# Separate semaphores for the expert row-number handshake, and a different Pool placeholder instruction ahead of the scatter and gather-back DMAs

A Trainium2 kernel in raw Bass, reviewed for correctness before it was run.

## The reference

~~~python
import jax
import jax.numpy as jnp
from jax import lax
import numpy as np
D_MODEL = 1024
BATCH = 1
SEQ = 256
DEPTH = 2
CHUNK = 64
N_MIXERS = 2
RMS_EPS = 1e-6
SWA_WINDOW = 128
SWA_CHUNKS = SWA_WINDOW // CHUNK
A_HEADS = 16
A_KV_HEADS = 4
A_GROUP = A_HEADS // A_KV_HEADS
A_HEAD_DIM = 64
A_Q_DIM = A_HEADS * A_HEAD_DIM
A_KV_DIM = A_KV_HEADS * A_HEAD_DIM
A_QKV_DIM = A_Q_DIM + 2 * A_KV_DIM
B_QK_HEADS = 8
B_V_HEADS = 16
B_HEAD_DIM = 128
B_QK_DIM = B_QK_HEADS * B_HEAD_DIM
B_V_DIM = B_V_HEADS * B_HEAD_DIM
B_CONV_DIM = 2 * B_QK_DIM + B_V_DIM
B_IN_DIM = B_CONV_DIM + B_V_DIM + 2 * B_V_HEADS
CONV_WIDTH = 4
D_FF_DENSE = 2816
N_EXPERTS = 8
TOP_K = 2
D_FF_EXPERT = 3584
kernel_name = 'hybrid_swa_sink_gdn_moe_trunk'
def rmsnorm(x, g):
    xf = x.astype(jnp.float32)
    y = xf * lax.rsqrt(jnp.mean(xf * xf, axis=-1, keepdims=True) + RMS_EPS)
    return (y * g.astype(jnp.float32)).astype(x.dtype)
def l2norm(x):
    return x * lax.rsqrt(jnp.sum(x * x, axis=-1, keepdims=True) + RMS_EPS)
def alibi_slopes():
    return jnp.exp2(-8.0 * jnp.arange(1, A_HEADS + 1, dtype=jnp.float32) / A_HEADS)
def chunk_band(t, nc):
    pad = [(0, 0)] * t.ndim
    parts = []
    for back in range(SWA_CHUNKS - 1, -1, -1):
        pad[1] = (back, 0)
        parts.append(jnp.pad(t, pad)[:, :nc])
    return jnp.concatenate(parts, axis=2)
def swa_sink_attention(h, w_qkv, b_qkv, sinks, w_o):
    bsz, seq, _ = h.shape
    nc = seq // CHUNK
    kb_len = SWA_CHUNKS * CHUNK
    qkv = h @ w_qkv + b_qkv
    q, k, v = jnp.split(qkv, [A_Q_DIM, A_Q_DIM + A_KV_DIM], axis=-1)
    q = q.reshape(bsz, nc, CHUNK, A_KV_HEADS, A_GROUP, A_HEAD_DIM)
    k = k.reshape(bsz, nc, CHUNK, A_KV_HEADS, A_HEAD_DIM)
    v = v.reshape(bsz, nc, CHUNK, A_KV_HEADS, A_HEAD_DIM)
    k_band = chunk_band(k, nc)
    v_band = chunk_band(v, nc)
    scores = jnp.einsum('bnqhgd,bnkhd->bhgnqk', q, k_band).astype(jnp.float32) * (A_HEAD_DIM ** -0.5)
    qi = jnp.arange(CHUNK)[:, None]
    kj = jnp.arange(kb_len)[None, :]
    dist = jnp.abs(qi + (SWA_CHUNKS - 1) * CHUNK - kj).astype(jnp.float32)
    slopes = alibi_slopes().reshape(A_KV_HEADS, A_GROUP, 1, 1, 1)
    scores = scores - slopes * dist
    key_chunk = jnp.arange(nc)[:, None] + kj // CHUNK - (SWA_CHUNKS - 1)
    valid = (key_chunk >= 0)[:, None, :]
    scores = jnp.where(valid, scores, -jnp.inf)
    sink = sinks.astype(jnp.float32).reshape(A_KV_HEADS, A_GROUP, 1, 1, 1)
    m = jnp.maximum(jnp.max(scores, axis=-1, keepdims=True), sink)
    p = jnp.exp(scores - m)
    probs = p / (jnp.sum(p, axis=-1, keepdims=True) + jnp.exp(sink - m))
    out = jnp.einsum('bhgnqk,bnkhd->bnqhgd', probs.astype(v.dtype), v_band)
    return out.reshape(bsz, seq, A_Q_DIM) @ w_o
def causal_depthwise_conv(x, w):
    k_w, ch = w.shape
    return lax.conv_general_dilated(x, w[:, None, :], window_strides=(1,), padding=[(k_w - 1, 0)],
                                    dimension_numbers=('NWC', 'WIO', 'NWC'), feature_group_count=ch)
def chunk_gated_delta_rule(q, k, v, beta, g):
    bsz, seq, nh, dk = q.shape
    dv = v.shape[-1]
    nc = seq // CHUNK
    def to_chunks(t):
        return t.reshape(bsz, nc, CHUNK, nh, -1).transpose(0, 3, 1, 2, 4)
    q, k, v = to_chunks(q), to_chunks(k), to_chunks(v)
    beta = beta.reshape(bsz, nc, CHUNK, nh).transpose(0, 3, 1, 2)
    gc = jnp.cumsum(g.reshape(bsz, nc, CHUNK, nh).transpose(0, 3, 1, 2), axis=-1)
    causal = jnp.tril(jnp.ones((CHUNK, CHUNK), dtype=bool))
    strict = jnp.tril(jnp.ones((CHUNK, CHUNK), dtype=bool), k=-1)
    decay = jnp.exp(jnp.where(causal, gc[..., :, None] - gc[..., None, :], -jnp.inf))
    k_beta = k * beta[..., None]
    a_low = jnp.where(strict, jnp.einsum('bhnid,bhnjd->bhnij', k_beta, k) * decay, 0.0)
    eye = jnp.eye(CHUNK, dtype=q.dtype)
    t_inv = lax.linalg.triangular_solve(eye + a_low, jnp.broadcast_to(eye, a_low.shape),
                                        left_side=True, lower=True, unit_diagonal=True)
    u = t_inv @ (v * beta[..., None])
    w = t_inv @ (k_beta * jnp.exp(gc)[..., None])
    attn_intra = jnp.einsum('bhnid,bhnjd->bhnij', q, k) * decay
    q_dec = q * jnp.exp(gc)[..., None]
    g_last = gc[..., -1]
    k_tail = k * jnp.exp(g_last[..., None] - gc)[..., None]
    def step(state, inp):
        q_n, u_n, w_n, a_n, kt_n, gl_n = inp
        v_new = u_n - w_n @ state
        o_n = q_n @ state + a_n @ v_new
        state = state * jnp.exp(gl_n)[..., None, None] + jnp.swapaxes(kt_n, -1, -2) @ v_new
        return state, o_n
    xs = tuple(jnp.moveaxis(t, 2, 0) for t in (q_dec, u, w, attn_intra, k_tail, g_last))
    state0 = jnp.zeros((bsz, nh, dk, dv), dtype=q.dtype)
    _, o = lax.scan(step, state0, xs)
    return o.transpose(1, 0, 3, 2, 4).reshape(bsz, seq, nh, dv)
def gated_deltanet(h, w_in, conv_w, a_log, dt_bias, norm_g, w_o):
    bsz, seq, _ = h.shape
    proj = h @ w_in
    qkv, z, b, a = jnp.split(proj, [B_CONV_DIM, B_CONV_DIM + B_V_DIM, B_CONV_DIM + B_V_DIM + B_V_HEADS], axis=-1)
    qkv = jax.nn.silu(causal_depthwise_conv(qkv, conv_w)).astype(jnp.float32)
    q, k, v = jnp.split(qkv, [B_QK_DIM, 2 * B_QK_DIM], axis=-1)
    rep = B_V_HEADS // B_QK_HEADS
    q = jnp.repeat(l2norm(q.reshape(bsz, seq, B_QK_HEADS, B_HEAD_DIM)) * (B_HEAD_DIM ** -0.5), rep, axis=2)
    k = jnp.repeat(l2norm(k.reshape(bsz, seq, B_QK_HEADS, B_HEAD_DIM)), rep, axis=2)
    v = v.reshape(bsz, seq, B_V_HEADS, B_HEAD_DIM)
    beta = jax.nn.sigmoid(b.astype(jnp.float32))
    g = -jnp.exp(a_log.astype(jnp.float32)) * jax.nn.softplus(a.astype(jnp.float32) + dt_bias.astype(jnp.float32))
    o = chunk_gated_delta_rule(q, k, v, beta, g)
    o = o * lax.rsqrt(jnp.mean(o * o, axis=-1, keepdims=True) + RMS_EPS) * norm_g.astype(jnp.float32)
    o = o * jax.nn.silu(z.astype(jnp.float32).reshape(bsz, seq, B_V_HEADS, B_HEAD_DIM))
    return o.reshape(bsz, seq, B_V_DIM).astype(h.dtype) @ w_o
def swiglu(h, w_gate, w_up, w_down):
    return (jax.nn.silu(h @ w_gate) * (h @ w_up)) @ w_down
def moe_swiglu(h, w_router, w_gate, w_up, w_down):
    bsz, seq, dm = h.shape
    t = h.reshape(-1, dm)
    logits = (t @ w_router).astype(jnp.float32)
    top_v, top_i = lax.top_k(logits, TOP_K)
    gates = jax.nn.softmax(top_v, axis=-1)
    comb = jnp.sum(jax.nn.one_hot(top_i, N_EXPERTS, dtype=jnp.float32) * gates[..., None], axis=1)
    comb = comb.astype(t.dtype)
    out = jnp.zeros_like(t)
    for e in range(N_EXPERTS):
        out = out + comb[:, e:e + 1] * swiglu(t, w_gate[e], w_up[e], w_down[e])
    return out.reshape(bsz, seq, dm)
def setup_inputs(seed: int = 0) -> dict:
    key = jax.random.key(seed)
    ks = jax.random.split(key, 24)
    n_a = (DEPTH + 1) // 2
    n_b = DEPTH // 2
    f32 = jnp.float32
    def w(k, shape, fan_in):
        return jax.random.normal(k, shape, f32) * (fan_in ** -0.5)
    dt = jnp.exp(jax.random.uniform(ks[9], (n_b, B_V_HEADS), f32, np.log(1e-3), np.log(1e-1)))
    return {
        'x': jax.random.normal(ks[0], (BATCH, SEQ, D_MODEL), f32),
        'norm_g': 1.0 + 0.02 * jax.random.normal(ks[1], (DEPTH, 2, D_MODEL), f32),
        'final_norm_g': 1.0 + 0.02 * jax.random.normal(ks[2], (D_MODEL,), f32),
        'attn_w_qkv': w(ks[3], (n_a, D_MODEL, A_QKV_DIM), D_MODEL),
        'attn_b_qkv': 0.02 * jax.random.normal(ks[4], (n_a, A_QKV_DIM), f32),
        'attn_sinks': 0.5 * jax.random.normal(ks[5], (n_a, A_HEADS), f32),
        'attn_w_o': w(ks[6], (n_a, A_Q_DIM, D_MODEL), A_Q_DIM),
        'dn_w_in': w(ks[7], (n_b, D_MODEL, B_IN_DIM), D_MODEL),
        'dn_conv_w': w(ks[8], (n_b, CONV_WIDTH, B_CONV_DIM), CONV_WIDTH),
        'dn_a_log': jnp.log(jax.random.uniform(ks[10], (n_b, B_V_HEADS), f32, 1.0, 16.0)),
        'dn_dt_bias': dt + jnp.log(-jnp.expm1(-dt)),
        'dn_norm_g': 1.0 + 0.02 * jax.random.normal(ks[11], (n_b, B_HEAD_DIM), f32),
        'dn_w_o': w(ks[12], (n_b, B_V_DIM, D_MODEL), B_V_DIM),
        'ffn_w_gate': w(ks[13], (n_a, D_MODEL, D_FF_DENSE), D_MODEL),
        'ffn_w_up': w(ks[14], (n_a, D_MODEL, D_FF_DENSE), D_MODEL),
        'ffn_w_down': w(ks[15], (n_a, D_FF_DENSE, D_MODEL), D_FF_DENSE),
        'moe_w_router': w(ks[16], (n_b, D_MODEL, N_EXPERTS), D_MODEL),
        'moe_w_gate': w(ks[17], (n_b, N_EXPERTS, D_MODEL, D_FF_EXPERT), D_MODEL),
        'moe_w_up': w(ks[18], (n_b, N_EXPERTS, D_MODEL, D_FF_EXPERT), D_MODEL),
        'moe_w_down': w(ks[19], (n_b, N_EXPERTS, D_FF_EXPERT, D_MODEL), D_FF_EXPERT),
    }
def reference(x, norm_g, final_norm_g, attn_w_qkv, attn_b_qkv, attn_sinks, attn_w_o,
              dn_w_in, dn_conv_w, dn_a_log, dn_dt_bias, dn_norm_g, dn_w_o,
              ffn_w_gate, ffn_w_up, ffn_w_down,
              moe_w_router, moe_w_gate, moe_w_up, moe_w_down):
    for i in range(DEPTH):
        j = i // N_MIXERS
        h = rmsnorm(x, norm_g[i, 0])
        if i % N_MIXERS == 0:
            x = x + swa_sink_attention(h, attn_w_qkv[j], attn_b_qkv[j], attn_sinks[j], attn_w_o[j])
        else:
            x = x + gated_deltanet(h, dn_w_in[j], dn_conv_w[j], dn_a_log[j], dn_dt_bias[j], dn_norm_g[j], dn_w_o[j])
        h = rmsnorm(x, norm_g[i, 1])
        f = i // 2
        if i % 2 == 0:
            x = x + swiglu(h, ffn_w_gate[f], ffn_w_up[f], ffn_w_down[f])
        else:
            x = x + moe_swiglu(h, moe_w_router[f], moe_w_gate[f], moe_w_up[f], moe_w_down[f])
    return rmsnorm(x, final_norm_g)
_drawn_inputs = setup_inputs
def setup_inputs(seed=0):
    import zlib
    import numpy as np
    out = dict(_drawn_inputs(seed))
    spreads = {}
    factors = {}
    for name, (base, spread) in spreads.items():
        noise = np.random.default_rng([zlib.crc32(name.encode()), seed]).standard_normal(out[name].shape)
        drawn = base * np.exp(spread * noise) if base else spread * noise
        out[name] = jnp.asarray(drawn.astype(out[name].dtype))
    for name, factor in factors.items():
        out[name] = (out[name] * factor).astype(out[name].dtype)
    return out
~~~

## The kernel before

This version failed with a data race:

~~~text
PsumBankConflict: PSUM bank conflict (core 0): DVE READ(bank6) and the earlier PE WRITE(bank6) both use PSUM bank 6, partitions 0-31, and nothing orders them: the earlier instruction is PE instruction #3983 and engine DVE is only synchronized with PE instructions through #3981. Two engines may not access one 2048-byte PSUM bank within the same 32-partition quadrant at the same time, reads included and whether or not their bytes overlap (here partitions 0-127 on PE and 0-127 on DVE): the bank is one single-ported RAM per partition and the hardware does not arbitrate. On trn2 the NEFF runs to completion and NRT reports TRAINIUM_NC_ERROR_TYPE_PSUM_COLLISION (NRT_EXEC_COMPLETED_WITH_ERR, code 1004), a colliding read can return corrupted data and a colliding Activation or DVE write is mostly dropped; measured for every pairing of a PE write, an Activation read or write and a DVE read or write in one block, clean across quadrants and across banks. Order the two with a semaphore wait, or put them on different banks. (neuron-cc's scheduler fences such pairs, in a pass concourse does not run; Tile serializes the accesses to each PSUM bank.)
Prior Instruction I-8606 :  PE Matmult out=[dt.float32@bank6_set:[[512, 128], [1, 17]]] in=[dt.float32@rowno_110_set+17:[[34, 128], [1, 17]], dt.float32@sel_107_set+128:[[256, 128], [1, 128]]] start_tensor_calc=False stop_tensor_calc=True tile_size=(128, 128) tile_position=(0, 0)  update:S[rows_psum]++1
[cut]
~~~

Parts that the change does not touch are left out, as marked.

~~~python
from contextlib import ExitStack
import numpy as np
import concourse.bass as bass
from concourse import mybir
ALU = mybir.AluOpType
ACT = mybir.ActivationFunctionType
F32 = mybir.dt.float32
F32R = mybir.dt.float32r
I32 = mybir.dt.int32
U32 = mybir.dt.uint32
AX_X = mybir.AxisListType.X
P = 128
SEQ = 256
TB = SEQ // P
D = 1024
KT = D // P
EPS = 1e-6
CHUNK = 64
NCH = SEQ // CHUNK
HEADS, KV_HEADS, HD = 16, 4, 64
QKV = (HEADS + 2 * KV_HEADS) * HD
PAIRS = HEADS // 2
DFF = 2816
QK_DIM, V_DIM, BH = 1024, 2048, 128
LEVELS = 7
VH = 16
GROUPS = 4
GH = VH // GROUPS
IN_DIM = 2 * QK_DIM + 2 * V_DIM + 2 * VH
NE = 8
FFE = 3584
ECH = 4
TURNS = 2 * NE
BIG = 1e30
PANEL = 2048
RAW, SPLIT = 6, 3
TABLE = {}
# ... lines 38 to 61 left out
def trunk(nc, x, norm_g, final_norm_g, w_qkv, b_qkv, sinks, w_o, w_in, conv_w, a_log, dt_bias, dn_norm_g,
          dn_w_o, f_gate, f_up, f_down, w_router, e_gate, e_up, e_down, tab, ali, out):
    sems = {}
    psum = [nc.alloc_psum_tensor(f"bank{n}", [P, 512], F32) for n in range(8)]
    bank = [b[:, :] for b in psum]
    base = (nc.sbuf_base + 63) // 64 * 64
    KB = 1024
# ... lines 69 to 75 left out
    X = at("X", TB * D, 112)[:, :].rearrange("p (b d) -> p b d", b=TB)
    tabs = at("tabs", 10 * P, 120)
    par = at("par", 964, 128)
    S = at("S", GH * BH, 131.875)[:, :].rearrange("p (h d) -> p h d", h=GH)
# ... lines 80 to 107 left out
    A = eight("A", 56)
    EB, T = eight("EB", 60), eight("T", 60)
    E, TT = eight("E", 64), eight("TT", 64)
# ... lines 111 to 123 left out
    rowno = at("rowno", TB * (TURNS + 1), W0 + 30)[:, :].rearrange("p (b e) -> p b e", b=TB)
    rowcol = at("rowcol", 4, W0 + 30.25)
    dump = at("dump", 2, W0 + 30.375)
    next_rows = at("next_rows", 1, W0 + 30.4375, I32)
    scatter_rows = at("scatter_rows", 1, W0 + 30.5, I32)
    y_rows = nc.dram_tensor("y_rows", [2 * SEQ + P, D], F32).ap()
# ... lines 130 to 146 left out
    ms, rs = small(2), small(2)
    halfneg = small(8)
    sink8 = small(8)
    mx, nm, es, ssum, rsum = ([att[:, (w * NCH + n) * 8:(w * NCH + n + 1) * 8] for n in range(NCH)] for w in range(5))
# ... lines 151 to 175 left out
    with ExitStack() as ctx:
        def sem(name):
            if name not in sems:
                sems[name] = ctx.enter_context(nc.semaphore(name))
# ... lines 180 to 194 left out
        QKV_COLS = (2 * 512, 0, 512)
        for n0 in QKV_COLS:
            wide(w_qkv, n0)
        P_WO = len(panels)
        for c in range(4):
            rows(w_o, c * 256)
        P_FFN = len(panels)
        FCH = DFF // 256
# ... lines 203 to 208 left out
        P_IN = len(panels)
        PROJ, WO = {}, {}
# ... lines 211 to 222 left out
        LIST = []
# ... lines 224 to 232 left out
        P_MOE = len(panels)
        EP = FFE // 256 * 3
        assert EP % RAW == 0 and EP % SPLIT == 0
        HEAD = 8
        B_MOE = P_MOE + HEAD
# ... lines 238 to 251 left out
        FILLED = ((2, 3, 4, 5, 6, 7, 7, 8, 9, 10, 11, 12, 12, 12), (2, 3, 4, 5, 6, 8, 9, 10, 11, 12, 13, 14, 15, 16),
                  (2, 3, 4, 5, 6, 8, 9, 10, 11, 12, 13, 14, 15, 16), (0, 0, 1, 2, 3, 4, 4, 4, 4, 4, 4, 4, 4, 4))
        AHEAD = ((4, 5, 6, 6, 7, 7, 8, 8, 9, 9), (4, 5, 6, 7, 8, 8, 9, 9, 10, 11), (4, 5, 6, 7, 8, 8, 9, 9, 10, 11),
                 (3, 3, 4, 4, 4, 4, 4, 4, 4, 4))
        LAST_BANKS = (6, 7, 0, 1)
# ... lines 257 to 365 left out
        def _(pool):
            pool.memset(halfneg, -0.5).then_inc(sem("pool_const"), 1)
            pool.wait_ge(sem("pool_const"), 1)
            def rsqrt(dst, src, n, asked, count, scale):
                pool.wait_ge(sem(asked), count)
                pool.tensor_scalar(src, src, scale, EPS, ALU.mult, ALU.add).then_inc(sem("mean_ready"), 1)
                powers[0] += 1
                pool.wait_ge(sem("mean_ready"), powers[0])
                pool.tensor_tensor(dst, src, halfneg[:, 0:n], ALU.pow).then_inc(sem("rs_ready"), 1)
            powers = [0]
            def spread_g(g):
# ... lines 377 to 391 left out
            pool.wait_ge(sem("pool_const"), 2)
            for n in range(4):
                pool.dma_start(y_rows[n * P:(n + 1) * P, :], zeros[:, :]).then_inc(sem("y_stored"), 16)
            pool.wait_ge(sem("gate_dve"), 2)
            pool.wait_ge(tab_loaded, 16)
            spread_g(0)
            pool.wait_ge(sem("y_stored"), 64)
            def scaled(g, src0, dst, fac):
                for b in range(TB):
                    s_ = qk[:, 4 * b + src0:4 * b + src0 + 2, :].unsqueeze(2).broadcast_to([P, 2, 2, P])
                    f_ = fac[:, b * VH + g * GH:b * VH + g * GH + GH].rearrange("p (k r) -> p k r", r=2)
                    f_ = f_.unsqueeze(3).broadcast_to([P, 2, 2, P])
                    d_ = dst[:, 4 * b:4 * b + 4, :].rearrange("p (k r) f -> p k r f", r=2)
                    i = pool.tensor_tensor(d_, s_, f_, ALU.mult)
                i.then_inc(sem("scaled"), 1)
            def even_columns(g, lv):
                if lv >= 3:
                    pool.wait_ge(sem("P_psum"), (g * (LEVELS - 1) + lv - 2) * 2)
                pool.tensor_copy(of_blocks(Ac[lv % 2], lv, None), of_blocks(A, lv, 0)).then_inc(sem("Ac_ready"), 1)
            for g in range(GROUPS):
                rsqrt(r8, ss8, 8, "qk_sums", g + 1, 1.0)
                pool.wait_ge(sem("decay_ready"), g + 1)
                for b in range(TB):
                    be = beta[:, b * VH + g * GH:b * VH + g * GH + GH].unsqueeze(2).broadcast_to([P, GH, P])
                    i = pool.tensor_tensor(EB[:, 4 * b:4 * b + 4, :], E[:, 4 * b:4 * b + 4, :], be, ALU.mult)
                i.then_inc(sem("EB_ready"), 1)
                pool.wait_ge(sem("qkn_ready"), g + 1)
                scaled(g, 0, qdec, egc)
                pool.wait_ge(sem("EB_ready"), g + 1)
                pool.tensor_tensor(E, E, tb_("tri").unsqueeze(1).broadcast_to([P, 8, P]), ALU.mult).then_inc(sem("masked"), 1)
                pool.wait_ge(sem("A_ready"), g + 1)
                even_columns(g, 1)
                even_columns(g, 2)
                scaled(g, 2, kbe, ebeta)
                scaled(g, 2, ktail, etail)
                for lv in range(3, LEVELS - 1):
                    even_columns(g, lv)
                pool.wait_ge(sem("z_ready"), g + 1)
                for b in range(TB):
                    z_ = group_part(g)[:, b, :].rearrange("p (h d) -> p h d", h=GH)
                    i = pool.tensor_tensor(z_, z_, ngain[:, :].unsqueeze(1).broadcast_to([P, GH, BH]), ALU.mult)
                i.then_inc(sem("zg_ready"), 1)
                if g + 1 < GROUPS:
                    pool.wait_ge(sem("dTT_psum"), 2 * (LEVELS - 1) * (g + 1))
                    spread_g(g + 1)
                for b in range(TB):
                    rsqrt(r8[:, 4 * b:4 * b + 4], ss8[:, 4 * b:4 * b + 4], 4, "sq_ready", 2 * g + 1 + b, 1.0 / BH)
            rsqrt(rs, ms, 2, "ms_ready", 4, 1.0 / D)
            def body(it, last):
                pool.wait_ge(sem("yrow_ready"), it + 1)
                pool.wait_ge(sem("scatter_rows_ready"), it + 1)
                pool.memset(rowcol[:, 3:4], 0.0)
                pool.indirect_dma_start(y_rows, bass.IndirectOffsetOnAxis(ap=scatter_rows[:, :].bitcast(U32), axis=0), yrow[:, :], None)\
                    .then_inc(sem("y_stored"), 16)
            pool.wait_ge(sem("npass_ready"), 1)
            final = last_turn(pool)
            with pool.Fori(0, final) as it:
                body(it, False)
            body(final, True)
            pool.wait_ge(sem("y_stored"), final * 16 + 80)
            pool.memset(rowcol[:, 3:4], 0.0)
            pool.dma_start(chosen, y_rows[0:2 * SEQ, :].rearrange("(k b p) d -> p k b d", b=TB, p=P)).then_inc(sem("chosen_loaded"), 16)
            rsqrt(rs, ms, 2, "ms_ready", 5, 1.0 / D)
        @block.scalar
        def _(act):
            chain = [0]
            def link(i):
                chain[0] += 1
                i.then_inc(sem("act_chain"), 1)
                act.wait_ge(sem("act_chain"), chain[0])
            def hi(n, v):
                act.wait_ge(landed[n % RAW], 16 * (v // RAW + 1))
                if v >= SPLIT:
                    act.wait_ge(panel_used, v - SPLIT + 1)
                if v == 0:
                    act.copy(whi[:, PANEL // 2:PANEL], raw[:, PANEL // 2:PANEL]).then_inc(hi_ready, 1)
                    return
                act.copy(slot(whi, n, SPLIT), slot(raw, n, RAW)).then_inc(hi_ready, 1)
            hi_panels = Split(hi)
            def split_hi(norm):
                for j in range(4):
                    act.wait_ge(sem("hT_psum"), 4 * norm + j + 1)
                    for k in range(2 * j, 2 * j + 2):
                        i = act.activation(xhi[:, k * SEQ:(k + 1) * SEQ], bank[j][:, k % 2 * SEQ:(k % 2 + 1) * SEQ],
                                           ACT.Copy, scale=gcol[:, norm * KT + k:norm * KT + k + 1])
                    i.then_inc(sem("xhi_ready"), 1)
            def sum_squares():
                for b in range(TB):
                    i = act.activation(squares[:, b, :], X[:, b, :], ACT.Square, accum_out=ms[:, b:b + 1])
                i.then_inc(sem("ms_ready"), 1)
            act.wait_ge(sem("warm_ready"), 1)
            act.activation(sa[:, 0:1], sa[:, 0:1], ACT.Square)
            act.wait_ge(sem("gcol_ready"), 1)
            split_hi(0)
            act.wait_ge(sem("first_half_landed"), 16)
            act.copy(whi[:, 0:PANEL // 2], raw[:, 0:PANEL // 2]).then_inc(sem("first_half_hi"), 1)
            hi_panels.upto(1)
            act.wait_ge(x_late, 16)
            act.wait_ge(x_loaded, 16)
            sum_squares()
            hi_panels.upto(3)
            act.wait_ge(sem("qkv_ready"), 1)
            act.copy(vsh[HD:P, 0, :], qkv[0:HD, 0, QKV - 256:])
            act.copy(vsh[0:HD, 1, :], qkv[HD:P, 0, QKV - 256:])
            act.copy(vsh[HD:P, 1, :], qkv[0:HD, 1, QKV - 256:]).then_inc(sem("vsh_ready"), 1)
            hi_panels.upto(4)
            def heads_sb(f0, f1, step):
                for f in range(f0, f1, step):
                    act.wait_ge(sem("head_psum"), f + 1)
                    act.copy(head_dst(f), head_src(f)).then_inc(sem("head_sb"), 1)
            heads_sb(0, 2, 1)
            hi_panels.upto(P_WO)
# ... lines 504 to 761 left out
        def _(dve):
# ... lines 763 to 800 left out
            dve.memset(vsh[0:HD, 0, :], 0.0).then_inc(sem("pads_ready"), 1)
            dve.wait_ge(sem("rows_psum"), 1)
            dve.tensor_copy(convw, bank[4][:, 4 * KT:4 * KT + P])
            dve.tensor_copy(gcol, bank[4][:, 0:4 * KT]).then_inc(sem("gcol_ready"), 1)
# ... lines 805 to 1069 left out
            def hidden(u, used, wide_):
                dve.wait_ge(sem("esil_ready"), u + 1)
                dve.wait_ge(panel_used, used)
                for h in range(2 if wide_ else 1):
                    s_ = slice(h * 512, (h + 1) * 512)
                    i = dve.tensor_tensor(ehid[:, s_], bank[2 + h], esil[:, s_], ALU.mult)
                i.then_inc(sem("ehid_ready"), 1)
            def hidden_lo(u, wide_):
                dve.wait_ge(sem("ehhi_ready"), u + 1)
                for h in range(2 if wide_ else 1):
                    s_ = slice(h * 512, (h + 1) * 512)
                    i = dve.tensor_tensor(ehlo[:, s_], bank[6 + h], ehhi[:, s_].bitcast(F32), ALU.subtract)
                i.then_inc(sem("ehlo_ready"), 1)
            def select(turn):
                for b in range(TB):
                    i = dve.tensor_scalar(sel[:, b, :], tb_("iota"), pos[:, b, bass.ds(turn, 1)], None, ALU.is_equal)
                i.then_inc(sem("sel_ready"), 1)
            def gathered_lo(done):
                for h in range(2):
                    dve.wait_ge(sem("gxhi_ready"), done + (h + 1))
                    s_ = slice(h * 512, (h + 1) * 512)
                    dve.tensor_tensor(xlo[:, s_], bank[6 + h], xhi[:, s_].bitcast(F32), ALU.subtract)\
                        .then_inc(sem("gxlo_ready"), 1)
            def add_chosen():
                dve.wait_ge(sem("chosen_loaded"), 16)
                for k in range(2):
                    for b in range(TB):
                        i = dve.scalar_tensor_tensor(out=X[:, b, :], in0=chosen[:, k, b, :], scalar=gt[:, 2 * k + b:2 * k + b + 1],
                                                     in1=X[:, b, :], op0=ALU.mult, op1=ALU.add)
                    link(i)
            def body(it, last):
                def lo_upto(i0, i1):
                    for i in range(i0, i1):
                        elo(B_MOE + i, it)
                def used(i):
                    return it * EP + (B_MOE + i)
                lo_upto(0, 3)
                hidden_lo(it * ECH, True)
                lo_upto(3, 4)
                lo_upto(4, 11)
                hidden(it * ECH + 1, used(D0), True)
                lo_upto(11, 12)
                lo_upto(12, 15)
                hidden_lo(it * ECH + 1, True)
                lo_upto(15, 20)
                if not last:
                    select(it + 1)
                lo_upto(20, 23)
                hidden(it * ECH + 2, used(D1), True)
                if not last:
                    dve.wait_ge(sem("y_stored"), it * 16 + 80)
                    dve.wait_ge(sem("rows_read"), it + 1)
                    dve.tensor_copy(scatter_rows[:, :], next_rows[:, :]).then_inc(sem("scatter_rows_ready"), 1)
                    dve.wait_ge(sem("scatter_rows_ready"), it + 2)
                    next_turn_rows(it + 1, it + 2).then_inc(sem("rows_read"), 1)
                lo_upto(23, 27)
                hidden_lo(it * ECH + 2, True)
                lo_upto(27, 31)
                hidden(it * ECH + 3, used(D2), False)
                if last:
                    add_chosen()
                    lo_upto(31, D3_LAST + 2)
                    hidden_lo(it * ECH + 3, False)
                    return
                gathered_lo(it * 2 + 2)
                lo_upto(31, 35)
                hidden_lo(it * ECH + 3, False)
                lo_upto(35, EP)
                hidden(it * ECH + 4, used(D3), True)
            def next_turn_rows(turn, count):
                dve.wait_ge(sem("rows_psum"), count)
                e_ = bank[6][:, bass.ds(turn + 1, 1)]
                link(dve.tensor_scalar(dump[:, 1:2], e_, 0.0, dump[:, 0:1], ALU.is_equal, ALU.mult))
                return dve.scalar_tensor_tensor(out=next_rows[:, :], in0=e_, scalar=-1.0, in1=dump[:, 1:2], op0=ALU.add, op1=ALU.add)
            dve.wait_ge(sem("gates_psum"), 4)
            for b in range(TB):
                i = dve.tensor_copy(lg[:, b * NE:(b + 1) * NE], bank[6 + b][:, 0:NE])
            link(i)
            topu = topi.bitcast(U32)
            for b in range(TB):
                i = dve.max(top[:, b * NE:(b + 1) * NE], lg[:, b * NE:(b + 1) * NE])
            link(i)
            for b in range(TB):
                i = dve.max_index(topu[:, b * NE:(b + 1) * NE], top[:, b * NE:(b + 1) * NE], lg[:, b * NE:(b + 1) * NE])
            link(i)
            link(dve.tensor_copy(tmp8, topu))
            t3 = top.rearrange("p (b e) -> p b e", b=TB)
            i3 = tmp8.rearrange("p (b e) -> p b e", b=TB)
            for b in range(TB):
                dve.tensor_scalar(oh1[:, b * NE:(b + 1) * NE], tb_("iota")[:, 0:NE], i3[:, b, 0:1], None, ALU.is_equal)
                i = dve.tensor_scalar(oh2[:, b * NE:(b + 1) * NE], tb_("iota")[:, 0:NE], i3[:, b, 1:2], None, ALU.is_equal)
            link(i)
            msk = own[:, 0:TB * NE]
            dve.tensor_tensor(earlier[:, NE:2 * NE], oh1[:, 0:NE], oh2[:, 0:NE], ALU.add)
            link(dve.tensor_tensor(msk, oh1, oh2, ALU.add))
            dve.tensor_tensor(earlier[:, 2 * NE:], own[:, 0:NE], own[:, NE:2 * NE], ALU.add).then_inc(sem("masks_ready"), 1)
            link(dve.tensor_tensor(e2[:, 0:2], t3[:, :, 1], t3[:, :, 0], ALU.subtract))
            dve.tensor_tensor(e2[:, 0:2], e2[:, 0:2], rs, ALU.mult).then_inc(sem("route_dve"), 1)
            h2_low(0)
            dve.wait_ge(sem("gates_psum"), 5)
            by_block = lambda t: t.rearrange("p (b e) -> p b e", b=TB)
            dve.tensor_reduce(cnt, bank[0][:, 2 * NE:3 * NE], AX_X, ALU.max)
            link(dve.tensor_tensor(pos[:, :, 0:NE], by_block(bank[0][:, 0:TB * NE]), by_block(msk), ALU.mult))
            link(dve.tensor_scalar(pos[:, :, 0:NE], pos[:, :, 0:NE], -1.0, None, ALU.add))
            select(0)
            h2_low(1)
            dve.tensor_scalar(pos[:, :, NE:TURNS], pos[:, :, 0:NE], -float(P), None, ALU.add)
            dve.tensor_scalar(pos[:, :, TURNS:], pos[:, :, 0:1], -float(2 * P), None, ALU.add)
            link(dve.tensor_scalar(cnt, cnt, float(P) + 0.5, 1.0, ALU.is_gt, ALU.mult))
            link(dve.tensor_copy(npass[:, :], cnt))
            dve.tensor_copy(cnt, cnt).then_inc(sem("npass_ready"), 1)
            elo(P_MOE, 0)
            gathered_lo(0)
            elo(P_MOE + 1, 0)
            elo(P_MOE + 2, 0)
            link(dve.tensor_reduce(rowcol[:, 2:3], tb_("tri"), AX_X, ALU.add))
            for b in range(TB):
                i = dve.tensor_scalar(rowcol[:, b:b + 1], rowcol[:, 2:3], -1.0, 129.0 + b * P, ALU.mult, ALU.add)
            link(i)
            for b in range(TB):
                dve.tensor_copy(rowno[:, b, 0:1], rowcol[:, b:b + 1])
                i = dve.tensor_scalar(rowno[:, b, 1:NE + 1], oh2[:, b * NE:(b + 1) * NE], float(SEQ), rowcol[:, b:b + 1], ALU.mult, ALU.add)
            link(i)
            link(dve.tensor_copy(rowno[:, :, NE + 1:], rowno[:, :, 1:NE + 1]))
            dve.tensor_scalar(dump[:, 0:1], rowcol[:, 2:3], -1.0, P + 2.0 * SEQ + 1.0, ALU.mult, ALU.add)
            link(dve.tensor_scalar(scatter_rows[:, :], rowcol[:, 2:3], -1.0, P + 2.0 * SEQ, ALU.mult, ALU.add))
            dve.tensor_copy(dump[:, 1:2], dump[:, 0:1]).then_inc(sem("scatter_rows_ready"), 1)
            dve.wait_ge(sem("route_act"), 1)
            link(dve.tensor_scalar(gt[:, 0:2], e2[:, 0:2], 1.0, None, ALU.add))
            link(dve.reciprocal(gt[:, 0:2], gt[:, 0:2]))
            link(dve.tensor_tensor(gt[:, 2:4], gt[:, 0:2], e2[:, 0:2], ALU.mult))
            for b in range(TB):
                s_ = slice(b * NE, (b + 1) * NE)
                i = dve.tensor_scalar(cmb[:, b, 1:NE + 1], oh1[:, s_], gt[:, b:b + 1], None, ALU.mult)
            link(i)
            for b in range(TB):
                s_ = slice(b * NE, (b + 1) * NE)
                i = dve.scalar_tensor_tensor(out=cmb[:, b, 1:NE + 1], in0=oh2[:, s_], scalar=gt[:, 2 + b:3 + b], in1=cmb[:, b, 1:NE + 1],
                                             op0=ALU.mult, op1=ALU.add)
            link(i)
            dve.tensor_copy(cmb[:, :, NE + 1:], cmb[:, :, 1:NE + 1])
            link(dve.tensor_copy(cmb[:, :, 0:1], cmb[:, :, NE:NE + 1]))
            for i in range(3, HEAD - 1):
                elo(P_MOE + i, 0)
            next_turn_rows(0, 1).then_inc(sem("rows_read"), 1)
            elo(P_MOE + HEAD - 1, 0)
            hidden(0, B_MOE, True)
            dve.wait_ge(sem("npass_ready"), 1)
            final = last_turn(dve)
            with dve.Fori(0, final) as it:
                body(it, False)
            body(final, True)
            for h in range(2):
                s_ = slice(h * 512, (h + 1) * 512)
                dve.wait_ge(sem("last_yhi_ready"), h + 1)
                dve.tensor_tensor(ylo[:, s_], bank[4 + h], yhi[:, s_].bitcast(F32), ALU.subtract).then_inc(sem("last_ylo_ready"), 1)
            for h in range(2):
                for b in range(TB):
                    dve.wait_ge(sem("last_comb_psum"), 2 * h + b + 1)
                    s_ = X[:, b, h * 512:(h + 1) * 512]
                    dve.scalar_tensor_tensor(out=s_, in0=bank[LAST_BANKS[2 * h + b]], scalar=cmb[:, b, NE:NE + 1], in1=s_,
                                             op0=ALU.mult, op1=ALU.add).then_inc(sem("last_added"), 1)
            dve.wait_ge(sem("last_added"), 4)
            link(dve.tensor_tensor_reduce(H3[:, 1, :], X[:, 1, :], X[:, 1, :], 1.0, 0.0, ALU.mult, ALU.add, ms[:, 1:2]))
            dve.wait_ge(sem("last_square_ready"), 1)
            dve.tensor_copy(ms[:, 1:2], ms[:, 1:2]).then_inc(sem("ms_ready"), 1)
            dve.wait_ge(gain_loaded, 32)
            dve.wait_ge(sem("rs_ready"), 5 + 3 * GROUPS)
            for b in range(TB):
                dve.scalar_tensor_tensor(out=H3[:, b, :], in0=X[:, b, :], scalar=rs[:, b:b + 1], in1=gain3[:, :],
                                         op0=ALU.mult, op1=ALU.mult).then_inc(sem("h_ready"), 1)
        @block.tensor
        def _(pe):
            def triple(ps, lhs_hi, lhs_lo, n, cols, start, stop):
                wh, wl = slot(whi, n, SPLIT)[:, cols], slot(wlo, n, SPLIT)[:, cols]
                pe.matmul(ps, lhs_hi, wh, start=start, stop=False)
                pe.matmul(ps, lhs_hi, wl, start=False, stop=False)
                return pe.matmul(ps, lhs_lo, wh, start=False, stop=stop)
            def xT(k, b):
                s_ = slice(k * SEQ + b * P, k * SEQ + (b + 1) * P)
                return xhi[:, s_], xlo[:, s_]
            def use(n):
                pe.wait_ge(lo_ready, n + 1)
            def first_panel(outs):
                for k0 in (0, 2):
                    pe.wait_ge(*((lo_ready, 1) if k0 else (sem("first_half_lo"), 1)))
                    pe.wait_ge(sem("xlo_ready"), k0 // 2 + 1)
                    for b in range(TB):
                        for k in (k0, k0 + 1):
                            i = triple(outs[b], *xT(k, b), 0, slice(k * 512, (k + 1) * 512), k == 0, False)
                i.then_inc(panel_used, 1)
                return 1
            def wide_panel(n, half, outs):
                if n == 0:
                    return first_panel(outs)
                use(n)
# ... lines 1266 to 1303 left out
            def transposed(h_, norm):
                for j in range(4):
# ... lines 1306 to 1314 left out
                    i.then_inc(sem("hT_psum"), 1)
            def keep_clock(count, o_):
                for _ in range(count):
                    pe.matmul(o_, spare[:, 0:P], spare[:, :], start=True, stop=True)
            pe.wait_ge(sem("spare_ready"), 1)
# ... lines 1320 to 1322 left out
            pe.transpose(bank[4][:, 0:4 * KT], grow[:, :], ident[0:4 * KT, 0:4 * KT])
            pe.transpose(bank[4][:, 4 * KT:4 * KT + P], cwrow[:, :], ident).then_inc(sem("rows_psum"), 1)
            transposed(X, 0)
            keep_clock(12, bank[7])
# ... lines 1327 to 1649 left out
            transposed(X, 3)
            pe.wait_ge(sem("router_ready"), 1)
            for k in range(KT):
                if k % 2 == 0:
                    pe.wait_ge(sem("hTf_ready"), k // 2 + 1)
                for b in range(TB):
                    i = pe.matmul(bank[6 + b][:, 0:NE], hTf[:, k, b * P:(b + 1) * P], wr[:, k * NE:(k + 1) * NE],
                                  start=k == 0, stop=k == KT - 1)
            i.then_inc(sem("gates_psum"), 1)
            keep_clock(13, bank[1])
            pe.wait_ge(sem("masks_ready"), 1)
            pe.matmul(bank[0][:, 0:3 * NE], tb_("tri"), own, start=True, stop=False)
            pe.matmul(bank[0][:, 0:3 * NE], tb_("ones"), earlier, start=False, stop=True).then_inc(sem("gates_psum"), 1)
            keep_clock(8, bank[1])
            pe.wait_ge(sem("h2lo_ready"), TB)
            def gxT(k):
                return xhi[:, k * P:(k + 1) * P], xlo[:, k * P:(k + 1) * P]
            def gate_up(n0, done, first, end):
                for j in range(first, end):
                    m, i = divmod(j, 4)
                    n = n0 + j
                    pe.wait_ge(lo_ready, done * EP + (n + 1))
                    for k in range(2):
                        kt = 2 * i + k
                        for h in range(2):
                            at_ = k * 1024 + h * 512
                            last = triple(bank[2 * m + h], *gxT(kt), n, slice(at_, at_ + 512), kt == 0, kt == KT - 1)
                    last.then_inc(panel_used, 1)
            def gate_up_half(n0, done, first, end):
                for j in range(first, end):
                    m, i = divmod(j, 2)
                    n = n0 + j
                    pe.wait_ge(lo_ready, done * EP + (n + 1))
                    for k in range(4):
                        kt = 4 * i + k
                        last = triple(bank[2 * m], *gxT(kt), n, slice(k * 512, (k + 1) * 512), kt == 0, kt == KT - 1)
                    last.then_inc(panel_used, 1)
            def down(n0, done, u, m0, m1, first, last):
                pe.wait_ge(sem("ehlo_ready"), u + 1)
                for m in range(m0, m1):
                    n = n0 + m
                    pe.wait_ge(lo_ready, done * EP + (n + 1))
                    for k in range(2):
                        s_ = slice((2 * m + k) * P, (2 * m + k + 1) * P)
                        for h in range(2):
                            i = triple(bank[4 + h], ehhi[:, s_], ehlo[:, s_], n, slice(k * 1024 + h * 512, k * 1024 + (h + 1) * 512),
                                       first and m == 0 and k == 0, last and m == m1 - 1 and k == 1)
                    i.then_inc(panel_used, 1)
            def row_numbers():
                for b in range(TB):
                    i = pe.matmul(bank[6][:, 0:TURNS + 1], sel[:, b, :].bitcast(F32), rowno[:, b, :], start=b == 0, stop=b == TB - 1)
                i.then_inc(sem("rows_psum"), 1)
            def hidden_T(u, wide_):
                pe.wait_ge(sem("ehid_ready"), u + 1)
                for k in range(8 if wide_ else 4):
                    i = pe.transpose(bank[6 + k // 4][:, k % 4 * P:(k % 4 + 1) * P], ehid[:, k * P:(k + 1) * P], ident)
                i.then_inc(sem("ehT_psum"), 1)
            def pick(tokens):
                pe.wait_ge(sem("sel_ready"), tokens + 1)
                for h in range(2):
                    s_ = slice(h * 512, (h + 1) * 512)
                    for b in range(TB):
                        pe.matmul(bank[6 + h], sel[:, b, :], h2hi[:, b, s_], start=b == 0, stop=False)
                        i = pe.matmul(bank[6 + h], sel[:, b, :], h2lo[:, b, s_], start=False, stop=b == TB - 1)
                    i.then_inc(sem("pick_psum"), 1)
            def gather(done):
                for h in range(2):
                    pe.wait_ge(sem("picked_ready"), done + (h + 1))
                    for k in range(4):
                        d_ = slice((4 * h + k) * P, (4 * h + k + 1) * P)
                        i = pe.transpose(bank[6 + h][:, k * P:(k + 1) * P], picked[:, d_], ident)
                    i.then_inc(sem("gath_psum"), 1)
            def body(it, last):
                hidden_T(it * ECH, True)
                gate_up(B_MOE + G1, it, 0, 8)
                pe.wait_ge(sem("yrow_ready"), it + 1)
                down(B_MOE + D0, it, it * ECH, 0, 3, True, False)
                if last:
                    for b in range(TB):
                        i = pe.transpose(bank[6][:, b * P:(b + 1) * P], sel[:, b, :].bitcast(F32), ident)
                    i.then_inc(sem("selT_psum"), 1)
                down(B_MOE + D0, it, it * ECH, 3, 4, False, False)
                if last:
                    pe.wait_ge(sem("selT_ready"), 1)
                hidden_T(it * ECH + 1, True)
                gate_up(B_MOE + G2, it, 0, 8)
                if not last:
                    pe.wait_ge(sem("ehlo_ready"), it * ECH + 2)
                    pe.wait_ge(sem("sel_ready"), it + 2)
                    row_numbers()
                down(B_MOE + D1, it, it * ECH + 1, 0, 4, False, False)
                if not last:
                    pe.wait_ge(sem("rows_read"), it + 2)
                hidden_T(it * ECH + 2, True)
                gate_up_half(B_MOE + G3, it, 0, 2)
                if not last:
                    pe.wait_ge(sem("ehlo_ready"), it * ECH + 3)
                    pick(it + 1)
                gate_up_half(B_MOE + G3, it, 2, 4)
                if not last:
                    gather(it * 2 + 2)
                down(B_MOE + D2, it, it * ECH + 2, 0, 4, False, False)
                if not last:
                    pe.wait_ge(sem("gxlo_ready"), it * 2 + 4)
                hidden_T(it * ECH + 3, False)
                if not last:
                    gate_up(B_MOE + GN, it, 0, 8)
                down(B_MOE + (D3_LAST if last else D3), it, it * ECH + 3, 0, 2, False, True)
            pe.wait_ge(sem("zeroed"), 1)
            pick(0)
            keep_clock(4, bank[1])
            gather(0)
            keep_clock(6, bank[1])
            pe.wait_ge(sem("gxlo_ready"), 2)
            gate_up(P_MOE, 0, 0, 4)
            pe.wait_ge(sem("scatter_rows_ready"), 1)
            row_numbers()
            gate_up(P_MOE, 0, 4, 8)
            pe.wait_ge(sem("rows_read"), 1)
            pe.wait_ge(sem("npass_ready"), 1)
            final = last_turn(pe)
            with pe.Fori(0, final) as it:
                body(it, False)
            body(final, True)
            pe.wait_ge(sem("ehlo_ready"), final * ECH + ECH)
            for h in range(2):
                pe.wait_ge(sem("last_ylo_ready"), h + 1)
                for b in range(TB):
                    s_, t_ = slice(h * 512, (h + 1) * 512), selT[:, b * P:(b + 1) * P]
                    pe.matmul(bank[LAST_BANKS[2 * h + b]], t_, yhi[:, s_], start=True, stop=False)
                    pe.matmul(bank[LAST_BANKS[2 * h + b]], t_, ylo[:, s_], start=False, stop=True).then_inc(sem("last_comb_psum"), 1)
_INS = ["x", "norm_g", "final_norm_g", "attn_w_qkv", "attn_b_qkv", "attn_sinks", "attn_w_o", "dn_w_in", "dn_conv_w",
        "dn_a_log", "dn_dt_bias", "dn_norm_g", "dn_w_o", "ffn_w_gate", "ffn_w_up", "ffn_w_down", "moe_w_router",
        "moe_w_gate", "moe_w_up", "moe_w_down"]
_SINGLE = ["attn_w_qkv", "attn_w_o", "dn_w_in", "dn_w_o", "ffn_w_gate", "ffn_w_up", "ffn_w_down",
           "moe_w_gate", "moe_w_up", "moe_w_down"]
def kernel(**inputs):
    import concourse.bacc as _bacc
    from concourse.bass_utils import run_bass_kernel_spmd as _run
    nc = _bacc.Bacc("TRN2", target_bir_lowering=False, num_devices=1)
    arrays, args = {}, []
    def given(name, a):
        arrays[name] = a
        return nc.dram_tensor(name, a.shape, mybir.dt.from_np(a.dtype), kind="ExternalInput").ap()
    for name in _INS:
        a = given(f"in_{name}_dram", np.ascontiguousarray(inputs[name]))
        args.append(a[0] if name in _SINGLE else a)
    args.append(given("table_dram", table()))
    args.append(given("alibi_dram", alibi()))
    args.append(nc.dram_tensor("out_0_dram", (1, SEQ, D), F32, kind="ExternalOutput").ap())
    trunk(nc, *args)
    r = _run(nc, [arrays], core_ids=[0])
    return r.results[0]["out_0_dram"]
~~~

## The change

The expert row numbers that PE leaves in bank 6 get their own pair of semaphores, `numbers_psum` and `numbers_read`. They no longer count on `rows_psum`, which the start of the kernel already uses for the transposed gain and convolution rows. The small Pool instruction that stands between the loop-valued waits and the `y_rows` DMAs becomes a `tensor_tensor` on the constant `halfneg` instead of a `memset`. The routing, the scatter and the arithmetic are meant to stay as they were.

~~~diff
--- before.py
+++ after.py
@@ -439,18 +439,18 @@
             rsqrt(rs, ms, 2, "ms_ready", 4, 1.0 / D)
             def body(it, last):
                 pool.wait_ge(sem("yrow_ready"), it + 1)
                 pool.wait_ge(sem("scatter_rows_ready"), it + 1)
-                pool.memset(rowcol[:, 3:4], 0.0)
+                pool.tensor_tensor(rowcol[:, 3:4], halfneg[:, 0:1], halfneg[:, 1:2], ALU.mult)
                 pool.indirect_dma_start(y_rows, bass.IndirectOffsetOnAxis(ap=scatter_rows[:, :].bitcast(U32), axis=0), yrow[:, :], None)\
                     .then_inc(sem("y_stored"), 16)
             pool.wait_ge(sem("npass_ready"), 1)
             final = last_turn(pool)
             with pool.Fori(0, final) as it:
                 body(it, False)
             body(final, True)
             pool.wait_ge(sem("y_stored"), final * 16 + 80)
-            pool.memset(rowcol[:, 3:4], 0.0)
+            pool.tensor_tensor(rowcol[:, 3:4], halfneg[:, 0:1], halfneg[:, 1:2], ALU.mult)
             pool.dma_start(chosen, y_rows[0:2 * SEQ, :].rearrange("(k b p) d -> p k b d", b=TB, p=P)).then_inc(sem("chosen_loaded"), 16)
             rsqrt(rs, ms, 2, "ms_ready", 5, 1.0 / D)
         @block.scalar
         def _(act):
@@ -1117,12 +1117,12 @@
                 lo_upto(20, 23)
                 hidden(it * ECH + 2, used(D1), True)
                 if not last:
                     dve.wait_ge(sem("y_stored"), it * 16 + 80)
-                    dve.wait_ge(sem("rows_read"), it + 1)
+                    dve.wait_ge(sem("numbers_read"), it + 1)
                     dve.tensor_copy(scatter_rows[:, :], next_rows[:, :]).then_inc(sem("scatter_rows_ready"), 1)
                     dve.wait_ge(sem("scatter_rows_ready"), it + 2)
-                    next_turn_rows(it + 1, it + 2).then_inc(sem("rows_read"), 1)
+                    next_turn_rows(it + 1, it + 2).then_inc(sem("numbers_read"), 1)
                 lo_upto(23, 27)
                 hidden_lo(it * ECH + 2, True)
                 lo_upto(27, 31)
                 hidden(it * ECH + 3, used(D2), False)
@@ -1136,9 +1136,9 @@
                 hidden_lo(it * ECH + 3, False)
                 lo_upto(35, EP)
                 hidden(it * ECH + 4, used(D3), True)
             def next_turn_rows(turn, count):
-                dve.wait_ge(sem("rows_psum"), count)
+                dve.wait_ge(sem("numbers_psum"), count)
                 e_ = bank[6][:, bass.ds(turn + 1, 1)]
                 link(dve.tensor_scalar(dump[:, 1:2], e_, 0.0, dump[:, 0:1], ALU.is_equal, ALU.mult))
                 return dve.scalar_tensor_tensor(out=next_rows[:, :], in0=e_, scalar=-1.0, in1=dump[:, 1:2], op0=ALU.add, op1=ALU.add)
             dve.wait_ge(sem("gates_psum"), 4)
@@ -1210,9 +1210,9 @@
             dve.tensor_copy(cmb[:, :, NE + 1:], cmb[:, :, 1:NE + 1])
             link(dve.tensor_copy(cmb[:, :, 0:1], cmb[:, :, NE:NE + 1]))
             for i in range(3, HEAD - 1):
                 elo(P_MOE + i, 0)
-            next_turn_rows(0, 1).then_inc(sem("rows_read"), 1)
+            next_turn_rows(0, 1).then_inc(sem("numbers_read"), 1)
             elo(P_MOE + HEAD - 1, 0)
             hidden(0, B_MOE, True)
             dve.wait_ge(sem("npass_ready"), 1)
             final = last_turn(dve)
@@ -1697,9 +1697,9 @@
                     i.then_inc(panel_used, 1)
             def row_numbers():
                 for b in range(TB):
                     i = pe.matmul(bank[6][:, 0:TURNS + 1], sel[:, b, :].bitcast(F32), rowno[:, b, :], start=b == 0, stop=b == TB - 1)
-                i.then_inc(sem("rows_psum"), 1)
+                i.then_inc(sem("numbers_psum"), 1)
             def hidden_T(u, wide_):
                 pe.wait_ge(sem("ehid_ready"), u + 1)
                 for k in range(8 if wide_ else 4):
                     i = pe.transpose(bank[6 + k // 4][:, k % 4 * P:(k % 4 + 1) * P], ehid[:, k * P:(k + 1) * P], ident)
@@ -1738,9 +1738,9 @@
                     pe.wait_ge(sem("sel_ready"), it + 2)
                     row_numbers()
                 down(B_MOE + D1, it, it * ECH + 1, 0, 4, False, False)
                 if not last:
-                    pe.wait_ge(sem("rows_read"), it + 2)
+                    pe.wait_ge(sem("numbers_read"), it + 2)
                 hidden_T(it * ECH + 2, True)
                 gate_up_half(B_MOE + G3, it, 0, 2)
                 if not last:
                     pe.wait_ge(sem("ehlo_ready"), it * ECH + 3)
@@ -1764,9 +1764,9 @@
             gate_up(P_MOE, 0, 0, 4)
             pe.wait_ge(sem("scatter_rows_ready"), 1)
             row_numbers()
             gate_up(P_MOE, 0, 4, 8)
-            pe.wait_ge(sem("rows_read"), 1)
+            pe.wait_ge(sem("numbers_read"), 1)
             pe.wait_ge(sem("npass_ready"), 1)
             final = last_turn(pe)
             with pe.Fori(0, final) as it:
                 body(it, False)
~~~

## The check

The check is the build for the chip, then a run in the instruction-level simulator with its race detector on. The run must end, and the outputs must be finite and agree with the reference within bounds. The ways it can end:

A. it passes
B. a data race: two accesses to the same memory (SBUF, PSUM or DRAM) that nothing orders, a PSUM bank conflict among them
C. a semaphore race: a wait that different increments can meet, or an increment or clear that is not ordered with a wait and can change what the wait sees
D. deadlock or hang: instructions wait on each other for ever, whether the build finds the cycle, the simulator stops, or the run times out
E. NaN or inf turns up in an output or on the way
F. wrong values: finite, but they differ from the reference by more than the check allows
G. a read of memory that was never written or still holds another tile's data, or an access out of bounds
H. the build refuses the kernel: no space, an operand or instruction that the hardware rules do not allow, or a check of the builder such as low-precision accumulation
I. the chip stops the program with an error

## The review, before the run

**The reported race.** `rows_psum` reaches 1 at the start, from `pe.transpose(bank[4][:, 4 * KT:4 * KT + P], ...)`. The old `next_turn_rows(0, 1)` was therefore satisfied long before `row_numbers()` ran. Now only `row_numbers` raises `numbers_psum`. The early DVE wait and PE increment keep `rows_psum`, one each.

**`numbers_psum` counts.** PE raises it once before the loop and once in each body that is not last, so it is `it + 2` after body `it`. DVE waits for 1, then `it + 2`. There is one producer, in order, so no other increment can meet the wait.

**`numbers_read` counts.** DVE raises it to 1 before the loop and to `it + 2` in body `it`. PE waits for 1 before the loop and for `it + 2` before `hidden_T(it * ECH + 2, True)`. DVE's own wait for `it + 1` covers the read of `next_rows` and the reuse of `dump[:, 1:2]`. Every visible use of `rows_read` is renamed. A leftover wait in the omitted ACT code would hang, but ACT has no evident need of one.

**Bank 6 before the loop.** `row_numbers()` follows `gxlo_ready` 2, which follows ACT's `gxhi_ready`, so the earlier readers are done. DVE reads after `numbers_psum` 1. PE overwrites only after `numbers_read` 1. Safe.

**Bank 6 in the loop.** PE waits `ehlo_ready` for `it * ECH + 2` before `row_numbers()`, which closes the ACT and DVE reads of the previous transposes. DVE's two reads end before `numbers_read`. At the end of a body, `down` waits `ehlo_ready` for `it * ECH + 4` before the next `hidden_T`. Safe.

**Deadlock.** PE reaches the first `row_numbers()` with panels 0 to 3 and `scatter_rows_ready` 1, all produced by DVE ahead of its wait. In the loop, `hidden(it * ECH + 2, used(D1), True)` already needs G2 finished, and `select(it + 1)` has run. PE then runs `row_numbers()` before D1 needs the panel that DVE splits later. No cycle.

**`scatter_rows` and `y_stored`.** Four zeroing DMAs give 64, and body `it` brings it to `it*16+80`. DVE overwrites `scatter_rows` only at that count. Pool's next scatter waits `scatter_rows_ready` for `it + 2`, so one scatter is in flight at a time. The final Pool wait, `final * 16 + 80`, equals the total. `scatter_rows_ready` ends at `final + 1`, what the last Pool body asks for.

**Values.** `rowcol[:, 2:3]` is 128 − p, so `rowno` is token + 1, plus 256 for a second choice. An empty slot gives 0 − 1 + 513 + p = 512 + p, inside the 640 rows and distinct per partition. Column `turn + 1` is at most 16 of 17. The integers are small and exact in fp32.

**`sel` reuse.** DVE's `select(it + 1)` comes after the previous `numbers_psum` wait and after `gathered_lo`, which follows the earlier `pick`. Safe.

**Pool placeholder.** `halfneg` is written once, behind `pool_const`, and the last `rsqrt` still reads it. The result, 0.25, goes to `rowcol[:, 3:4]`, which no visible code reads; DVE uses columns 0 to 2. All operands are [P, 1] fp32 in SBUF, a legal Pool form. Successive writes to that column carry no semaphore of their own. They come from one engine on the same partitions, so each Q7 core rewrites only its own 16, and a full scatter lies between them.

**Least trusted place.** The scatter loop around `pool.indirect_dma_start`, together with its placeholder. The earlier run stopped before it, and ACT's side (`yrow`) and the placement of `chosen` are not shown.

Chances: A 68%, B 11%, C 2%, D 5%, E 1%, F 6%, G 2%, H 4%, I 1%.

Forecast: A

## The result

The version failed with a data race.

~~~text
RaceCondition: Single-core race (core 0)
WRITE(rowcol_111) without proper synchronization with prior op WRITE(rowcol_111) which is Pool instruction #119, but this WRITE is only synchronized with Pool instructions through #118.
Prior Instruction I-1013 :  PL TensorTensor wait:S[scatter_rows_ready]>=R[Pool_tmp_1009] out=[dt.float32@rowcol_111_set+3:[[4, 128], [1, 1]]] in=[dt.float32@par_56_set+4:[[964, 128], [1, 1]], dt.float32@par_56_set+5:[[964, 128], [1, 1]]] op=AluOpType.mult 
Current Instruction I-1013 :  PL TensorTensor wait:S[scatter_rows_ready]>=R[Pool_tmp_1009] out=[dt.float32@rowcol_111_set+3:[[4, 128], [1, 1]]] in=[dt.float32@par_56_set+4:[[964, 128], [1, 1]], dt.float32@par_56_set+5:[[964, 128], [1, 1]]] op=AluOpType.mult 
~~~

## The repair

A later version passed the same check. Against the failing version:

~~~diff
--- before.py
+++ after.py
@@ -121,19 +121,19 @@
     sel = at("sel", TB * P, W0 + 20, F32R)[:, :].rearrange("p (b s) -> p b s", b=TB)
     selT = at("selT", TB * P, W0 + 21, F32R)
     picked = at("picked", D, W0 + 16)
     rowno = at("rowno", TB * (TURNS + 1), W0 + 30)[:, :].rearrange("p (b e) -> p b e", b=TB)
     rowcol = at("rowcol", 4, W0 + 30.25)
     dump = at("dump", 2, W0 + 30.375)
     next_rows = at("next_rows", 1, W0 + 30.4375, I32)
     scatter_rows = at("scatter_rows", 1, W0 + 30.5, I32)
     y_rows = nc.dram_tensor("y_rows", [2 * SEQ + P, D], F32).ap()
-    yrow = at("yrow", D, W0 + 50)
+    yrow = at("yrow", D, W0 + 34)
     zeros = at("zeros", D, W0 + 0)
     chosen = at("chosen", 2 * TB * D, W0 + 0)[:, :].rearrange("p (k b d) -> p k b d", k=2, b=TB)
     yhi = at("yhi", D, W0 + 22, F32R)
     ylo = at("ylo", D, W0 + 26, F32R)
     esil = at("esil", 1024, W0 + 54)
     ehid = at("ehid", 1024, W0 + 58)
     ehhi = at("ehhi", 1024, W0 + 62, F32R)
     ehlo = at("ehlo", 1024, W0 + 66, F32R)
     hTf = at("hTf", KT * SEQ, W0 + 34)[:, :].rearrange("p (k t) -> p k t", k=KT)
@@ -434,28 +434,28 @@
                 if g + 1 < GROUPS:
                     pool.wait_ge(sem("dTT_psum"), 2 * (LEVELS - 1) * (g + 1))
                     spread_g(g + 1)
                 for b in range(TB):
                     rsqrt(r8[:, 4 * b:4 * b + 4], ss8[:, 4 * b:4 * b + 4], 4, "sq_ready", 2 * g + 1 + b, 1.0 / BH)
             rsqrt(rs, ms, 2, "ms_ready", 4, 1.0 / D)
             def body(it, last):
                 pool.wait_ge(sem("yrow_ready"), it + 1)
                 pool.wait_ge(sem("scatter_rows_ready"), it + 1)
-                pool.tensor_tensor(rowcol[:, 3:4], halfneg[:, 0:1], halfneg[:, 1:2], ALU.mult)
+                pool.nop()
                 pool.indirect_dma_start(y_rows, bass.IndirectOffsetOnAxis(ap=scatter_rows[:, :].bitcast(U32), axis=0), yrow[:, :], None)\
                     .then_inc(sem("y_stored"), 16)
             pool.wait_ge(sem("npass_ready"), 1)
             final = last_turn(pool)
             with pool.Fori(0, final) as it:
                 body(it, False)
             body(final, True)
             pool.wait_ge(sem("y_stored"), final * 16 + 80)
-            pool.tensor_tensor(rowcol[:, 3:4], halfneg[:, 0:1], halfneg[:, 1:2], ALU.mult)
+            pool.nop()
             pool.dma_start(chosen, y_rows[0:2 * SEQ, :].rearrange("(k b p) d -> p k b d", b=TB, p=P)).then_inc(sem("chosen_loaded"), 16)
             rsqrt(rs, ms, 2, "ms_ready", 5, 1.0 / D)
         @block.scalar
         def _(act):
             chain = [0]
             def link(i):
                 chain[0] += 1
                 i.then_inc(sem("act_chain"), 1)
                 act.wait_ge(sem("act_chain"), chain[0])
@@ -1133,20 +1133,19 @@
                     return
                 gathered_lo(it * 2 + 2)
                 lo_upto(31, 35)
                 hidden_lo(it * ECH + 3, False)
                 lo_upto(35, EP)
                 hidden(it * ECH + 4, used(D3), True)
             def next_turn_rows(turn, count):
                 dve.wait_ge(sem("numbers_psum"), count)
                 e_ = bank[6][:, bass.ds(turn + 1, 1)]
-                link(dve.tensor_scalar(dump[:, 1:2], e_, 0.0, dump[:, 0:1], ALU.is_equal, ALU.mult))
-                return dve.scalar_tensor_tensor(out=next_rows[:, :], in0=e_, scalar=-1.0, in1=dump[:, 1:2], op0=ALU.add, op1=ALU.add)
+                return dve.tensor_tensor(next_rows[:, :], e_, dump[:, 0:1], ALU.add)
             dve.wait_ge(sem("gates_psum"), 4)
             for b in range(TB):
                 i = dve.tensor_copy(lg[:, b * NE:(b + 1) * NE], bank[6 + b][:, 0:NE])
             link(i)
             topu = topi.bitcast(U32)
             for b in range(TB):
                 i = dve.max(top[:, b * NE:(b + 1) * NE], lg[:, b * NE:(b + 1) * NE])
             link(i)
             for b in range(TB):
@@ -1185,20 +1184,22 @@
             link(dve.tensor_reduce(rowcol[:, 2:3], tb_("tri"), AX_X, ALU.add))
             for b in range(TB):
                 i = dve.tensor_scalar(rowcol[:, b:b + 1], rowcol[:, 2:3], -1.0, 129.0 + b * P, ALU.mult, ALU.add)
             link(i)
             for b in range(TB):
                 dve.tensor_copy(rowno[:, b, 0:1], rowcol[:, b:b + 1])
                 i = dve.tensor_scalar(rowno[:, b, 1:NE + 1], oh2[:, b * NE:(b + 1) * NE], float(SEQ), rowcol[:, b:b + 1], ALU.mult, ALU.add)
             link(i)
             link(dve.tensor_copy(rowno[:, :, NE + 1:], rowno[:, :, 1:NE + 1]))
-            dve.tensor_scalar(dump[:, 0:1], rowcol[:, 2:3], -1.0, P + 2.0 * SEQ + 1.0, ALU.mult, ALU.add)
-            link(dve.tensor_scalar(scatter_rows[:, :], rowcol[:, 2:3], -1.0, P + 2.0 * SEQ, ALU.mult, ALU.add))
+            link(dve.scalar_tensor_tensor(out=rowno[:, :, 1:], in0=rowno[:, :, 1:], scalar=-2.0 * SEQ - 1.0, in1=pos[:, :, 0:TURNS],
+                                          op0=ALU.add, op1=ALU.subtract))
+            link(dve.tensor_scalar(dump[:, 0:1], rowcol[:, 2:3], -1.0, P + 2.0 * SEQ, ALU.mult, ALU.add))
+            link(dve.tensor_copy(scatter_rows[:, :], dump[:, 0:1]))
             dve.tensor_copy(dump[:, 1:2], dump[:, 0:1]).then_inc(sem("scatter_rows_ready"), 1)
             dve.wait_ge(sem("route_act"), 1)
             link(dve.tensor_scalar(gt[:, 0:2], e2[:, 0:2], 1.0, None, ALU.add))
             link(dve.reciprocal(gt[:, 0:2], gt[:, 0:2]))
             link(dve.tensor_tensor(gt[:, 2:4], gt[:, 0:2], e2[:, 0:2], ALU.mult))
             for b in range(TB):
                 s_ = slice(b * NE, (b + 1) * NE)
                 i = dve.tensor_scalar(cmb[:, b, 1:NE + 1], oh1[:, s_], gt[:, b:b + 1], None, ALU.mult)
             link(i)
~~~

## Which parts matter

Each of these was run through the same check:

- the repair without its part at lines 130 to 130 (from `yrow = at("yrow", D, W0 + 50)`) of the failing version: passed the check
- the repair without its part at lines 452 to 452 (from `pool.tensor_tensor(rowcol[:, 3:4], halfneg[:, 0:1], halfneg[:, 1:2], A`) of the failing version: passed the check
- only the part of the repair at lines 443 to 443 (from `pool.tensor_tensor(rowcol[:, 3:4], halfneg[:, 0:1], halfneg[:, 1:2], A`) of the failing version: failed with a data race ("RaceCondition: Single-core race (core 0) / READ(dump_112) without proper synchronization with prior op WRITE(dump_112) which is DVE instruction #736, but this READ is only synchronized with DVE instructions through #735. / Prior Instruction I-3769 : DVE TensorScalarPtr out=[dt.float32@dump_112_set+1:[[2, 128], [1, 1]]] in=[dt.float32@bank6_set:R[DVE_tmp_3772][[512, 128], [1, 1]], 0, dt.float32@dump_112_set:[[2, 128], [1, 1]]] op0=AluOpType.is_equal reverse0=False op1=AluOpType.mult reverse1=False apply_transpose=False is_tensor_scalar_addr=False is_scala")
- only the part of the repair at lines 130 to 130 (from `yrow = at("yrow", D, W0 + 50)`) of the failing version: failed with a data race, as before
- only the part of the repair at lines 452 to 452 (from `pool.tensor_tensor(rowcol[:, 3:4], halfneg[:, 0:1], halfneg[:, 1:2], A`) of the failing version: failed with a data race, as before
- only the part of the repair at lines 1142 to 1143 (from `link(dve.tensor_scalar(dump[:, 1:2], e_, 0.0, dump[:, 0:1], ALU.is_equ`) of the failing version: failed with a data race, as before

## Why

**The fault.** Pool's loop body ends with these two instructions:

`pool.tensor_tensor(rowcol[:, 3:4], halfneg[:, 0:1], halfneg[:, 1:2], ALU.mult)`

`pool.indirect_dma_start(y_rows, ..., yrow[:, :], None)` with `.then_inc(sem("y_stored"), 16)`

The first writes `rowcol[:, 3:4]` on every trip and raises no semaphore. Only the DMA raises one. The tool names I-1013 as both the prior and the current instruction, so two executions of one loop instruction conflict. The pair is write after write on one [P, 1] column.

**Why the handshake does not order them.** On trip 0 Pool waits, starts the placeholder and issues the scatter. The scatter's completion brings `y_stored` to 80. DVE waits for `it * 16 + 80` and raises `scatter_rows_ready` to 2. Pool's trip 1 waits for that and starts the placeholder again.

That path runs from the DMA through DVE back to Pool. The DMA reads `yrow` and `scatter_rows`, not `rowcol`, and waits for nothing that the placeholder signals. Its completion therefore proves that the DMA finished, not that the preceding tensor instruction did. Hence Pool instruction #119 is uncovered and the order reaches only #118. The last printed Pool increment before the loop is the `rs_ready` of the `rsqrt` that waits for `ms_ready` 4. That fits #118, but the numbering is not printed.

The change did not create this. The `memset` it replaced wrote the same column with no increment. The earlier run stopped at the bank 6 conflict first, so the `memset` form in the loop was not run past that point.

**What removes it.** The repair at line 443 puts `pool.nop()` in place of the write. With no write there is no pair to order, so this is a cure. No printed line reads the column. Run alone, this part moves the failure to a different race, on `dump`.

**The second race.** `next_turn_rows` writes `dump[:, 1:2]` under `link(...)` and reads it in the next instruction. The operand offset `R[DVE_tmp_3772]` marks a loop copy. The ACT `link` that is printed waits for a count fixed when the program is built. If DVE's has the same form, the wait is already met on a second trip before that trip's write ends.

The repair replaces both instructions with `dve.tensor_tensor(next_rows[:, :], e_, dump[:, 0:1], ALU.add)`. This needs the new `rowno` and `dump` arithmetic. A chosen slot p gives (token + 1 + 256·second − 513 − p) + (512 + p) = token + 256·second. An empty slot gives 512 + p. These are the old row numbers. Lines 1142 to 1143 alone leave the reported race standing.

**What is not needed.** The repair passes without the `yrow` move at line 130. It also passes without line 452, where the remaining placeholder is the only printed write to that column. Each of these alone fails as before.

**Not settled.** The smallest set supported is line 443 with lines 1142 to 1143 and the `rowno`/`dump` rewrite. That exact set, with both spare parts left out, was not run. Nor was giving the placeholder an increment and a wait. DVE's `link` is not printed.

## On a chip

The reported pair would probably do no harm: both executions write the same 0.25 to a column that no printed line reads, and the Trainium skill's GPSIMD Engine Reference says core k always handles the same 16 partitions and finishes its share of one instruction before starting the next. The `dump` race behind it is a same-engine read after write; the skill's page VectorE: DVE Perf Modes measured stale reads in that situation, so scatter rows could be wrong. Neither was run on a chip here.

## The review in hindsight

The review reached the right place and closed it. It named the scatter loop "together with its placeholder" as least trusted, and wrote: "Successive writes to that column carry no semaphore of their own. They come from one engine on the same partitions, so each Q7 core rewrites only its own 16, and a full scatter lies between them."

The first sentence is the fault. The rest argues about silicon, while the check was the race detector. It also takes "a full scatter lies between" as an ordering. The increment sits on `indirect_dma_start`, so `y_stored` says nothing about the placeholder's completion. The same Pool code shows the needed pattern: `rsqrt` puts `.then_inc(sem("mean_ready"), 1)` and a wait between its own two instructions. B was left at 11%.

It also wrote that DVE's wait for `it + 1` "covers the read of `next_rows` and the reuse of `dump[:, 1:2]`". That covers reuse between trips, not the write and read of `dump[:, 1:2]` inside one call of `next_turn_rows`, which depend on `link`. DVE's `link` is left out, but ACT's printed one waits for a build-time count, which was reason to question any `link` inside `Fori`.

The counts for `numbers_psum` and `numbers_read` were sound; no printed run faults them.

## What to carry to other kernels

When an instruction in a runtime loop writes memory and raises no semaphore, look for an edge from its own completion to its next execution. A later DMA issued from the same engine, which does not wait for that instruction's completion, is not that edge when it completes, even if the value written is never used. A placeholder that only stands behind a wait should write nothing, as the `nop` here does. Also check any helper that waits for a count fixed at build time before using it inside a runtime loop.
